# A change to a kernel

A Trainium2 kernel in Tile. Each change is traced through the code before it is run; then its result is given, and at the end why.

## The inputs

From the reference program:

~~~python
D_MODEL = 1024
BATCH = 1
SEQ = 512
DEPTH = 2
HEAD_DIM = 64
N_MEM_HEADS = 4
MEM_WIDTH = N_MEM_HEADS * HEAD_DIM
SEQ_WIDTH = D_MODEL - MEM_WIDTH
N_MEM = 256
ROPE_THETA = 10000.0
DSA_HEADS = SEQ_WIDTH // HEAD_DIM
IDX_HEADS = 8
IDX_DIM = 64
DSA_MAX_TOPK = 256
SPARSE_Q_BLOCK = 32
GLA_HEADS = 4
GLA_DV = SEQ_WIDTH // GLA_HEADS
GLA_DK = GLA_DV // 2
GLA_GATE_RANK = 16
GLA_TAU = 16.0
GLA_CHUNK = 64
N_GROUPS = 4
EXPERTS_PER_GROUP = 8
EXPERT_TOPK = 2
EXPERT_FF = 256
ALPHA = (2 * DEPTH) ** 0.25
BETA = (8 * DEPTH) ** -0.25
LN_EPS = 1e-5
RMS_EPS = 1e-6
N_DSA_LAYERS = (DEPTH + 1) // 2
N_GLA_LAYERS = DEPTH // 2
DSA_SPLITS = [SEQ_WIDTH, SEQ_WIDTH, SEQ_WIDTH, IDX_HEADS * IDX_DIM, IDX_DIM, IDX_HEADS, MEM_WIDTH]
GLA_SPLITS = [GLA_HEADS * GLA_DK, GLA_HEADS * GLA_DK, SEQ_WIDTH, SEQ_WIDTH, GLA_GATE_RANK, MEM_WIDTH]
DSA_IN_WIDTH = sum(DSA_SPLITS)
GLA_IN_WIDTH = sum(GLA_SPLITS)
kernel_name = "hybrid_dsa_gla_memory_hmoe_deepnorm"
~~~

The reference program's inputs, by name, type and shape:

~~~text
x: float32 [1, 512, 1024]
mem: float32 [1, 256, 1024]
positions: int32 [1, 512]
dsa_w_in: float32 [1, 1024, 3144]
dsa_idx_k_g: float32 [1, 64]
dsa_idx_k_b: float32 [1, 64]
gla_w_in: float32 [1, 1024, 2576]
gla_w_gate: float32 [1, 16, 384]
gla_b_gate: float32 [1, 384]
gla_norm_g: float32 [1, 192]
w_mem_kv: float32 [2, 1024, 512]
w_out: float32 [2, 1024, 1024]
ln1_g: float32 [2, 1024]
ln1_b: float32 [2, 1024]
ln2_g: float32 [2, 1024]
ln2_b: float32 [2, 1024]
moe_w_group: float32 [2, 1024, 4]
moe_b_group: float32 [2, 4]
moe_w_router: float32 [2, 4, 1024, 8]
moe_b_router: float32 [2, 4, 8]
moe_w13: float32 [2, 4, 8, 1024, 512]
moe_w2: float32 [2, 4, 8, 256, 1024]
~~~

## The kernel

This version passes the check below. Parts that the changes do not touch are left out, as marked.

~~~python
import itertools
import math
from contextlib import ExitStack, contextmanager, nullcontext
import numpy as np
import concourse.bass as bass
import concourse.tile as tile
from concourse import mybir
from concourse._compat import with_exitstack
F32 = mybir.dt.float32
F32R = mybir.dt.float32r
BF16 = mybir.dt.bfloat16
I32 = mybir.dt.int32
# ... lines 13 to 16 left out
S = 512
NT = S // P
D = 1024
KD = D // P
# ... lines 21 to 28 left out
NE = 32
FF = 256
CAP = 64
QE = 4
# ... lines 33 to 105 left out
class Block:
# ... lines 107 to 118 left out
    def free(self):
        self.arena.put(self)
class Arena:
# ... lines 122 to 131 left out
    def get(self, n, low=False):
# ... lines 133 to 135 left out
        for lo, hi in zip(edge[::2], edge[1::2]):
            for i in sorted({*range(lo, hi - u + 1, u), *range(hi - u, lo - 1, -u)}):
# ... lines 138 to 140 left out
        if best is None:
            raise MemoryError(f"{n} of {self.room()} free")
# ... lines 143 to 162 left out
class Ring:
    def __init__(self, arena, n, count):
        self.blocks = arena.many(count, n)
    def next(self):
        self.blocks.append(self.blocks.pop(0))
        return self.blocks[-1]
    def free(self, n=None):
        for _ in range(n or len(self.blocks)):
            self.blocks.pop(0).free()
# ... lines 172 to 196 left out
class Trunk:
# ... lines 198 to 207 left out
        self.ar = Arena(self.nc, ARENA)
# ... lines 209 to 242 left out
    def split(self, raw, hi, lo, eng=None):
        self.nc.scalar.activation(hi, raw, AF.Copy)
        (eng or self.nc.vector).tensor_sub(lo, raw, hi.bitcast(F32))
    def split_piece(self, view, n, q, kp=2, to=None):
        if not to and self.place in INPL:
# ... lines 248 to 250 left out
        hi, lo = to or (self.ar.get(kp * n), self.ar.get(kp * n))
        self.split(raw.v(kp * n), hi.v(kp * n, dt=F32R), lo.v(kp * n, dt=F32R))
        raw.free()
        return hi, lo, n, kp
    def split_later(self, view, n, q, kp):
        raw = self.ar.get(kp * n)
        self.nc.sync.dma_start(raw.v(kp, n), view[:, kp * q:kp * (q + 1), :])
        def rest():
            hi = self.ar.get(kp * n)
            self.split(raw.v(kp * n), hi.v(kp * n, dt=F32R), raw.v(kp * n, dt=F32R))
            return hi, raw, n, kp
# ... lines 262 to 264 left out
    def piece(self, pieces, k, c0=0, c1=None):
        hi, lo, n, kp = pieces[k // pieces[0][3]]
        at = (k % kp) * n + c0
        w = (n if c1 is None else c1) - c0
        return hi.v(w, dt=F32R, at=at), lo.v(w, dt=F32R, at=at)
    def free_pieces(self, pieces):
        for hi, lo, _, _ in pieces:
            hi.free()
            lo.free()
# ... lines 274 to 288 left out
        nc.vector.tensor_copy(self.before_b, self.c("before"))
# ... lines 290 to 306 left out
    def rope_tables(self):
# ... lines 308 to 344 left out
        tmp.free()
# ... lines 346 to 415 left out
    def attend_start(self):
        self.pr, self.pt = Ring(self.ar, 512, 3), Ring(self.ar, 512, 4)
    def attend_end(self):
        self.pr.free()
        self.pt.free()
# ... lines 421 to 511 left out
    def clear(self, Y, quarter):
# ... lines 513 to 516 left out
        zb.free()
    def dsa_layer(self, Y):
        nc, tc, ar = self.nc, self.tc, self.ar
# ... lines 520 to 544 left out
        qms, kds = Ring(ar, 256, 4), Ring(ar, P, 4)
# ... lines 546 to 574 left out
        for b in (kgb, qms, kds):
            b.free()
# ... lines 577 to 600 left out
        memory = self.mem_attention(qmT, kmT, vm, mix)
# ... lines 602 to 610 left out
        for half in range(2):
# ... lines 612 to 614 left out
            if half:
                run(choice)
                run(memory)
                for b in (self.rope_b, qiT_b, kiT_b, acc_b, qmT_b, kv_b):
                    b.free()
# ... lines 620 to 637 left out
        for b in (qT_b, kT_b, v_b, bias_b):
            b.free()
# ... lines 640 to 655 left out
    def post_mixer(self, layer, mix, xsrc, mixer):
        nc, ar, wk = self.nc, self.ar, self.wk
# ... lines 658 to 660 left out
        xb = ar.many(NT, D)
        for i in range(NT):
            nc.sync.dma_start(xb[i].v(D), xsrc[:, i, :])
        N = 256
        st = wk.tile([P, NT, D // N, 6], F32, name="lst", bufs=1)
        def project(c, i, w):
# ... lines 667 to 669 left out
            xa = xb[i].v(N, at=c * N)
            nc.vector.scalar_tensor_tensor(xa, xa, ALPHA, ps[:, :N], op0=OP.mult, op1=OP.add)
            nc.vector.bn_stats(st[:, i, c, :], xa)
        def norm(i):
            x = xb[i].v(D)
# ... lines 675 to 681 left out
        def turn(i):
            x = xb[i].v(D)
# ... lines 684 to 690 left out
        def logits(i):
            x, xT = xb[i].v(D), xTs[i]
# ... lines 693 to 696 left out
            self.copy_act(hi[i], x)
            nc.gpsimd.tensor_sub(lo[i], x, hi[i].bitcast(F32))
# ... lines 699 to 727 left out
        for c in range(done, NC):
# ... lines 729 to 739 left out
            hb, hi, lo = [], [], [b.v(D, dt=F32R) for b in xb]
            self.prefetch(layer)
            with self.in_order():
                for i in range(NT + 3):
                    if i < NT:
                        project(c, i, w)
                        norm(i)
                        for b in mix.tiles[i]:
                            b.free()
                        hb.append(ar.get(D))
                        hi.append(hb[i].v(D, dt=F32R))
# ... lines 751 to 759 left out
        for h, l in mix.cols.values():
            h.free()
            l.free()
        return xb, hb, hi, lo
# ... lines 764 to 915 left out
    def expert_hidden(self, xe, e4, w13):
        nc, wk = self.nc, self.wk
        h = self.mm([P, 512])
        for k in range(KD):
            w = w13(k)
            for c in range(2):
                nc.tensor.matmul(h[c * CAP:(c + 1) * CAP, 0:256], xe[k][:, e4 * CAP:(e4 + 1) * CAP],
                                 w[:, c * 256:(c + 1) * 256], start=(k == 0), stop=(k == KD - 1))
        sa = wk.tile([P, P], F32, name="sa")
        nc.scalar.activation(sa, h[:, 0:P], AF.Silu)
        nc.vector.tensor_mul(sa, sa, h[:, P:2 * P])
        t = self.transposes([sa])
        aT = wk.tile([P, P], F32, name="aT", bufs=3)
        nc.vector.tensor_copy(aT, t[:, 0, :])
        return aT
    def gather(self, q, hi, lo, meanwhile=()):
        nc, wk = self.nc, self.wk
        W = QE * CAP
        oh = wk.tile([P, NT, W], F32R, name="oh", bufs=1)
        for i, n in ((0, 2), (2, 1), (3, 1)) if not q else ((0, 2), (2, 2)):
            ins = nc.vector.tensor_tensor(oh[:, i:i + n].rearrange("p i (e c) -> p i e c", e=QE),
                                          self.c("iota")[:, None, None, 0:CAP].to_broadcast([P, n, QE, CAP]),
                                          self.slm[:, i:i + n, q * QE:(q + 1) * QE, None].to_broadcast([P, n, QE, CAP]),
                                          OP.is_equal)
        if meanwhile:
            with self.tc.issue_after(ins.ins):
                for f in meanwhile:
                    f()
        xe = [v[:, k] for v in (self.xe.next().v(KD // 2, W) for _ in range(2)) for k in range(KD // 2)]
        def products(k, tiles=range(NT)):
            for i in tiles:
                for part in (hi, lo):
                    nc.tensor.matmul(pss[k // 2][:, k % 2, :], part[i][:, k * P:(k + 1) * P], oh[:, i, :],
                                     start=(i == 0 and part is hi), stop=(i == NT - 1 and part is lo))
        pss = {}
        for k2 in range(KD // 2):
            if k2 not in pss:
                pss[k2] = self.mm([P, 2, W])
            ps = pss[k2]
            if q or k2 > 1:
                products(2 * k2)
                products(2 * k2 + 1)
            elif k2 == 0:
                pss[1] = self.mm([P, 2, W])
                for tiles in (range(NT - 1), (NT - 1,)):
                    products(0, tiles)
                    products(2, tiles)
                products(1)
                products(3)
            for kk in range(2):
                k = 2 * k2 + kk
                g, b = self.gT[:, 0, k:k + 1], self.gT[:, 1, k:k + 1]
                if kk:
                    nc.scalar.activation(xe[k], ps[:, kk, :], AF.Identity, bias=b, scale=g)
                else:
                    nc.vector.tensor_scalar(xe[k], ps[:, kk, :], g, b, op0=OP.mult, op1=OP.add)
        pi = self.pv([P, QE // 2, 2, 3])
        for j in range(QE // 2):
            e = q * QE + 2 * j
            for i in range(NT):
                nc.tensor.matmul(pi[:, j], oh[:, i, 2 * j * CAP:2 * (j + 1) * CAP], self.V[:, i, e:e + 2, :],
                                 start=(i == 0), stop=(i == NT - 1))
        val = self.sm.tile([P, QE // 2, 3], F32, name="val")
        for s in range(2):
            nc.vector.tensor_copy(val[s * CAP:(s + 1) * CAP], pi[s * CAP:(s + 1) * CAP, :, s, :])
        wt = self.sm.tile([P, QE // 2], F32, name="wts")
        nc.vector.tensor_add(wt, val[:, :, 1], val[:, :, 2])
        tmp = self.sm.tile([P, QE // 2], F32, name="slt")
        if q < NE // QE - UNG:
            nc.vector.tensor_scalar(tmp, val[:, :, 0], 0.5, 8192.0, op0=OP.is_lt, op1=OP.mult)
            idx = self.sm.tile([P, QE // 2], I32, name="idx")
            nc.vector.scalar_tensor_tensor(idx, val[:, :, 0], -1.0, tmp, op0=OP.add, op1=OP.add)
            return xe, wt, idx
        nc.vector.tensor_scalar(tmp, val[:, :, 0], S + 0.5, -float(S), op0=OP.is_gt, op1=OP.mult)
        nc.vector.tensor_add(tmp, tmp, val[:, :, 0])
        return xe, wt, tmp
    def moe(self, layer, hi, lo, hb, xb, Y, done):
        nc, wk, ar = self.nc, self.wk, self.ar
        NQ = NE // QE
        scat = []
        got, spread = self.gather(0, hi, lo, (self.routing_rows,)), []
        for q in range(NQ):
# ... lines 998 to 1015 stand in the diff
                    for s in range(2):
                        e4 = 2 * j + s
                        w = self.loaded.pop((layer, q * QE + e4))
                        aTs.append(self.expert_hidden(xe, e4, w[1].__getitem__))
                        ws.append(w)
                        for blk in w[0][0]:
                            blk.free()
                        if last and FILL == 0:
                            fill(2 * s)
                            fill(2 * s + 1)
# ... lines 1026 to 1031 stand in the diff
                if local:
                    yb = (ar.get(D), ar.get(D))
                    yh, yl = (b.v(D, dt=F32R) for b in yb)
                else:
                    ys = wk.tile([P, D], F32, name="ys", tag="ys")
                for c in range(2):
                    y = self.pv([P, 512])
                    for f in range(2):
                        for s in range(2):
                            nc.tensor.matmul(y[s * CAP:(s + 1) * CAP, :], aTs[s][:, f * CAP:(f + 1) * CAP],
                                             ws[s][2][2 * f + c], start=(f == 0), stop=(f == 1))
                    cs = slice(c * 512, (c + 1) * 512)
                    if local:
                        nc.scalar.activation(yh[:, cs], y, AF.Copy, scale=wt[:, j:j + 1])
                        nc.vector.scalar_tensor_tensor(yl[:, cs], y, wt[:, j:j + 1], yh[:, cs].bitcast(F32),
                                                       op0=OP.mult, op1=OP.subtract)
                    else:
                        nc.scalar.activation(ys[:, cs], y, AF.Copy, scale=wt[:, j:j + 1])
                for w in ws:
                    for blk in w[0][1]:
                        blk.free()
                if local:
                    ohb = ar.get(S)
                    oh = ohb.v(S, dt=F32R)
                    nc.vector.tensor_scalar(oh, self.c("iota"), idx[:, j:j + 1], None, op0=OP.is_equal)
                    spread.append((oh, yh, yl, (ohb, *yb)))
                    if q == NQ - 2 and j == 0:
                        continue
                    self.combine(layer, hb, spread, done if last else None)
                    for _, _, _, bs in spread:
                        for b in bs:
                            b.free()
                    spread = []
                    continue
                if (q, j) == OVF_AT:
                    self.overflow(layer, hi, lo, Y)
                st = nc.gpsimd.indirect_dma_start(
                    out=Y, out_offset=bass.IndirectOffsetOnAxis(ap=idx[:, j:j + 1], axis=0),
                    in_=ys, in_offset=None, bounds_check=2 * S - 1, oob_is_err=False)
                for s in scat:
                    self.tc.declare_no_dep(st.ins, s.ins, reason="rows of other slots")
                scat.append(st)
    def overflow(self, layer, hi, lo, Y):
        nc, tc, wk = self.nc, self.tc, self.wk
        bs = self.ar.many(2, 512)
        ob = self.ar.get(2048)
        count = nc.values_load(self.novf[0:1, 0:1], min_val=0, max_val=MAXBLK - 1)
        with tc.For_i(0, count, 1) as n:
            e = nc.values_load(self.ovf_e[0:1, bass.ds(n, 1)], engines=[mybir.EngineType.SP], min_val=0, max_val=NE - 1)
            pm = wk.tile([P, 3, NT], F32, name="opm", bufs=1)
            off = wk.tile([P, 1], F32, name="oof", bufs=1)
            nc.sync.dma_start(pm.rearrange("p a i -> p (a i)"), self.ovf_pm[bass.ds(e, 1)].rearrange("o p i -> p (o i)"))
            nc.sync.dma_start(off, self.ovf_off[0:1, bass.ds(n, 1)].to_broadcast([P, 1]))
            w13, w2 = (lambda k, src=src: self.load_rows(src, k, bs[k % 2])[0] for src in self.expert_rows(layer, e))
            nc.vector.tensor_scalar(pm[:, 0, :], pm[:, 0, :], off, None, op0=OP.subtract)
            oh = ob.v(NT, CAP)
            for i in range(NT):
                nc.vector.tensor_scalar(oh[:, i, :], self.c("iota")[:, 0:CAP], pm[:, 0, i:i + 1], None, op0=OP.is_equal)
            xe = [ob.v(CAP, at=256 + k * CAP) for k in range(KD)]
            ps = self.mm([P, KD, CAP])
            for k in range(KD):
                for i in range(NT):
                    for part in (hi, lo):
                        nc.tensor.matmul(ps[:, k, :], part[i].bitcast(F32)[:, k * P:(k + 1) * P], oh[:, i, :],
                                         start=(i == 0 and part is hi), stop=(i == NT - 1 and part is lo))
            for k in range(KD):
                nc.vector.tensor_scalar(xe[k], ps[:, k, :], self.gT[:, 0, k:k + 1], self.gT[:, 1, k:k + 1],
                                        op0=OP.mult, op1=OP.add)
            pi = self.pv([P, 512])
            for i in range(NT):
                nc.tensor.matmul(pi[:CAP, 0:2], oh[:, i, :], pm[:, 1:3, i], start=(i == 0), stop=(i == NT - 1))
            val = wk.tile([CAP, 2], F32, name="oval", bufs=1)
            nc.vector.tensor_copy(val, pi[:CAP, 0:2])
            big = wk.tile([CAP, 1], F32, name="obig", bufs=1)
            nc.vector.tensor_scalar(big, val[:, 0:1], 0.5, 8192.0, op0=OP.is_lt, op1=OP.mult)
            idx = wk.tile([CAP, 1], I32, name="oidx", bufs=1)
            nc.vector.scalar_tensor_tensor(idx, val[:, 0:1], -1.0, big, op0=OP.add, op1=OP.add)
            ys = wk.tile([P, D], F32, name="ys", tag="ys")
            aT = self.expert_hidden(xe, 0, w13)
            for c in range(2):
# ... lines 1112 to 1119 left out
        for blk in (*bs, ob):
            blk.free()
    def residual(self, layer, hb, xb):
        nc, ar = self.nc, self.ar
        gb = ar.get(D), ar.get(D)
        g, b = gb[0].v(D), gb[1].v(D)
        self.spread_norm("ln1_g", g)
        self.spread_norm("ln1_b", b)
        nc.gpsimd.tensor_scalar(b, b, ALPHA, None, op0=OP.mult)
        for i in range(NT):
            x = hb[i].v(D)
            nc.vector.tensor_add(x, hb[i].v(D, dt=F32R).bitcast(F32), xb[i].v(D, dt=F32R).bitcast(F32))
            nc.vector.scalar_tensor_tensor(x, x, ALPHA, g, op0=OP.mult, op1=OP.mult)
            nc.gpsimd.tensor_add(x, x, b)
        for blk in (*gb, *xb):
            blk.free()
    def read_back(self, Y, hb):
        nc, ar = self.nc, self.ar
# ... lines 1138 to 1141 left out
        def add(i):
            x, y = hb[i].v(D), yb[i].v(2, D)
# ... lines 1144 to 1151 left out
            if not YPE[i]:
                yb[i].free()
        self.yb = yb
        return add
    def combine(self, layer, hb, spread, done):
        nc, ar, sm = self.nc, self.ar, self.sm
        if done:
# ... lines 1159 to 1162 left out
            self.rows.free()
            sqb = ar.get(D)
        st = {}
        def add(i):
            x = hb[i].v(D)
# ... lines 1168 to 1179 left out
            if pe:
                self.yb[i].free()
# ... lines 1182 to 1243 left out
        for blk in (*hb, gb, sqb):
            blk.free()
    def gla_x(self):
        nc = self.nc
        xT = [(self.ar.get(4 * S), self.ar.get(4 * S), S, 4) for _ in range(2)]
        def fill(i, x2):
            for h in range(2):
                t = self.transposes([x2[:, (4 * h + j) * P:(4 * h + j + 1) * P] for j in range(4)])
                hi, lo = (b.v(4, S, dt=F32R)[:, :, i * P:(i + 1) * P] for b in xT[h][:2])
                self.copy_act(hi, t)
                nc.vector.tensor_sub(lo, t, hi.bitcast(F32))
        return xT, fill
    def gla_layer(self, x, kv, Y):
        nc, ar, wk = self.nc, self.ar, self.wk
# ... lines 1258 to 1294 left out
        az_b.free()
        a1T_b.free()
# ... lines 1297 to 1309 left out
        memory = self.mem_attention(qmT, kmT, vm, mix)
# ... lines 1311 to 1314 left out
        qmT_b.free()
        kv_b.free()
# ... lines 1317 to 1321 left out
        gt_b.free()
# ... lines 1323 to 1359 left out
        for b in (kT_b, qT_b, bT_b):
            b.free()
# ... lines 1362 to 1384 left out
        kl_b.free()
# ... lines 1386 to 1390 left out
    def gla_out(self, mix, atT, v, qb, st, sr, blocks):
# ... lines 1392 to 1430 left out
        for b in blocks:
            b.free()
    def gla_intra(self, kT, qT, bT, atT):
        nc, ar = self.nc, self.ar
        nc.gpsimd.memset(atT, 0.0)
        ad_b = ar.get(GH * NT * 32)
        ad = ad_b.v(GH * NT, 32)
        nc.gpsimd.memset(ad, 0.0)
        sizes = (64, 32, 16, 8, 4, 2, 1, 0)
        room = [ar.get(GH * S) for _ in range(IBUF)]
        def factors(li, B):
            f_b = room[li % IBUF]
            f = f_b.v(GH, S, parts=GDK)
            halves = lambda t: t.rearrange("p h (n u b) -> p (h n) u b", u=2, b=B)
            bv, fv, kv, qv = (halves(t) for t in (bT, f, kT, qT))
            n = GH * S // (2 * B)
            ref = bv[:, :, 0, B - 1:B].to_broadcast([GDK, n, B])
            nc.vector.tensor_sub(fv[:, :, 0, :], ref, bv[:, :, 0, :])
            nc.vector.tensor_sub(fv[:, :, 1, :], bv[:, :, 1, :], ref)
            nc.scalar.activation(f, f, AF.Exp)
            nc.gpsimd.tensor_mul(fv[:, :, 0, :], fv[:, :, 0, :], kv[:, :, 0, :])
            nc.vector.tensor_mul(fv[:, :, 1, :], fv[:, :, 1, :], qv[:, :, 1, :])
            return f
        def products(li, B, kk, qq):
            if B == 64:
                pps = [self.sc([64, 2, NT, 64]) for _ in range(2)]
                for h in range(GH):
                    for i in range(NT):
                        nc.tensor.matmul(pps[h // 2][:, h % 2, i, :], kk[:, h, i * P:i * P + 64],
                                         qq[:, h, i * P + 64:(i + 1) * P], start=True, stop=True)
                for a, pp in enumerate(pps):
                    nc.vector.tensor_copy(atT[0:64, 2 * a:2 * a + 2, :, 64:128], pp)
            elif B == 32:
                ps = self.sc([P, GH, NT, 32])
                for h in range(GH):
                    for i in range(NT):
                        for c in (0, 2):
                            o = i * P + c * 32
                            nc.tensor.matmul(ps[c * 32:(c + 1) * 32, h, i, :], kk[:, h, o:o + 32],
                                             qq[:, h, o + 32:o + 64], start=True, stop=True)
                for c in (0, 2):
                    nc.vector.tensor_copy(atT[c * 32:(c + 1) * 32, :, :, (c + 1) * 32:(c + 2) * 32],
                                          ps[c * 32:(c + 1) * 32])
            else:
                ps = self.sc([P, GH, NT, 32])
                for h in range(GH):
                    for i in range(NT):
                        for c in range(4):
                            o = i * P + c * 32
                            nc.tensor.matmul(ps[c * 32:(c + 1) * 32, h, i, :], kk[:, h, o:o + 32],
                                             qq[:, h, o:o + 32], start=True, stop=True)
                nc.vector.copy_predicated(ad, self.masks[:, li - 2, None, :].to_broadcast([P, GH * NT, 32]),
                                          ps.rearrange("p h i b -> p (h i) b"))
        waiting = []
        for li, B in enumerate(sizes):
            f = factors(li, B) if B else None
            waiting.append((li, B, kT if f is None else f, qT if f is None else f))
            if len(waiting) == IBUF:
                products(*waiting.pop(0))
            yield
        for w in waiting:
            products(*w)
            yield
        for b in room:
            b.free()
        for c in range(4):
            self.copy_act(atT[c * 32:(c + 1) * 32, :, :, c * 32:(c + 1) * 32].rearrange("p h i b -> p (h i) b"),
                          ad[c * 32:(c + 1) * 32])
        ad_b.free()
        self.dump("atT", atT)
    def run(self):
        nc = self.nc
        self.pools()
        self.nload, self.loaded = [0, 0], {}
        self.later, self.part = [], None
        xsrc = self.ins["x"].rearrange("(i p) d -> p i d", p=P)
        x2d = self.dram.tile([S, D], F32, name="x2d")
        Y = [self.dram.tile([2 * S, D], F32, name="Y", tag=f"Y{layer}") for layer in range(2)]
        self.place = 0
        with self.phase("dsa"):
            mix, mixer = self.dsa_layer(Y[0])
# ... lines 1512 to 1518 stand in the diff
                return
            with self.phase(f"moe{layer}"):
                if layer:
                    def done(i, x):
                        nc.scalar.dma_start(self.out[i * P:(i + 1) * P, :], x)
                else:
                    def done(i, x):
                        if not i:
                            self.next = self.gla_x()
                        self.next[1](i, x)
                        nc.scalar.dma_start(x2d[i * P:(i + 1) * P, :], x)
                self.moe(layer, hi, lo, hb, xb, Y[layer], done)
            if self.stop == f"x2_{layer}":
                return
            if layer == 0:
                self.place = 1
                with self.phase("gla"):
                    mix, mixer = self.gla_layer(self.next[0], self.kv, Y[1])
                xsrc = x2d.rearrange("(i p) d -> p i d", p=P)
@with_exitstack
def trunk_kernel(ctx: ExitStack, tc: tile.TileContext, ins, out, dbg=None, stop=None):
    Trunk(ctx, tc, ins, out, dbg, stop).run()
def layout(inp):
    f = lambda a: np.ascontiguousarray(a)
    g = {k: np.asarray(v) for k, v in inp.items()}
    x, mem = g["x"][0], g["mem"][0]
    r = {
        "x": f(x),
        "xT": f(x.T.reshape(KD, P, S).transpose(1, 0, 2)),
        "memT": f(mem.T.reshape(KD, P, NMEM).transpose(1, 0, 2)),
        "pos": f(g["positions"][0].reshape(NT, P).T),
        "consts": f(CONSTS),
    }
    for n in ("dsa_w_in", "dsa_idx_k_g", "dsa_idx_k_b", "gla_w_in", "gla_norm_g", "w_mem_kv", "w_out",
              "ln1_g", "ln1_b", "ln2_g", "ln2_b"):
        r[n] = f(g[n])
    r["ln1T"] = f(np.stack([g["ln1_g"], g["ln1_b"]], 1).reshape(2, 2, KD, P).transpose(0, 3, 1, 2))
    r["wg"] = f(np.concatenate([g["gla_w_gate"][0], g["gla_b_gate"]], 0))
    wr = np.concatenate([g["moe_w_group"], g["moe_w_router"].transpose(0, 2, 1, 3).reshape(2, D, NE)], 2)
    r["wr"] = f(wr.reshape(2, KD, P, 36).transpose(0, 2, 1, 3))
    r["br"] = f(np.concatenate([g["moe_b_group"], g["moe_b_router"].reshape(2, NE)], 1))
    w13 = g["moe_w13"].reshape(2, NE, KD, P, 2, 2, P)
    r["w13"] = f(w13.transpose(0, 1, 3, 2, 5, 4, 6).reshape(2, NE, P, KD, 512))
    r["w2"] = f(g["moe_w2"].reshape(2, NE, 2, P, D).transpose(0, 1, 3, 2, 4))
    return r
def build(nc, arrays, dbg_shapes=None, stop=None):
    ins = {n: nc.dram_tensor("in_" + n, a.shape, mybir.dt.from_np(a.dtype), kind="ExternalInput").ap()
           for n, a in arrays.items()}
    out = nc.dram_tensor("out_0_dram", (S, D), F32, kind="ExternalOutput").ap()
    dbg = {n: nc.dram_tensor("dbg_" + n, s, F32, kind="ExternalOutput").ap() for n, s in (dbg_shapes or {}).items()}
    with tile.TileContext(nc) as tc:
        trunk_kernel(tc, ins, out, dbg, stop)
def kernel(**inputs):
    import concourse.bacc as bacc
    from concourse.bass_utils import run_bass_kernel_spmd
    nc = bacc.Bacc("TRN2", target_bir_lowering=False, num_devices=1)
    arrays = layout(inputs)
    build(nc, arrays)
    r = run_bass_kernel_spmd(nc, [{"in_" + n: a for n, a in arrays.items()}], core_ids=[0])
    return r.results[0]["out_0_dram"].reshape(1, S, D)
~~~

## The check

Each version is built for the chip and then run in the instruction-level simulator with its race detector on. The run must end, and the outputs must be finite and agree with the reference within bounds. A version can fail by a data race, a semaphore race, a deadlock, NaN or inf, wrong values, a read of memory that it has not written, or a refusal by the build. The simulator fills memory that was never written with NaN and refuses most reads of bytes that still belong to an earlier tile. Tile gives a tile its slot at its first write; tiles of one tag take their slots in the order in which the code first writes them, while other ready work may be reordered; a deadlock over slots is found when the kernel is built. The race detector takes semaphore waits and drains, with what follows from them, as order. Queue order serves between TensorE's matmuls and transposes, except in the row-tile case below; on another engine it does not order a compute instruction's write after an earlier compute instruction's read, whatever the distance. It also counts as data races, when nothing orders them, two engines on one PSUM bank and 32-partition quadrant, reads included; two matmuls from different row tiles of one tiling mode into one bank and quadrant; and two Pool instructions in which different Q7 cores both read or both write the same 16 partitions, the cores being counted from each operand's start partition. A wait on an engine's compute instruction covers its earlier compute instructions. Most reads of SBUF or PSUM bytes last written under another tensor's name are refused, padding included.

## Change 1, to the kernel above

~~~diff
--- before.py
+++ after.py
@@ -998,18 +998,12 @@
             xe, wt, idx = got
             for j in range(QE // 2):
                 aTs, ws = [], []
-                if j == 1 and q + 1 < NQ:
-                    got = self.gather(q + 1, hi, lo)
                 if (q, j) == KV_AT and not layer and not KV1A:
                     self.kv = run(self.mem_kv(1))
                 if (q, j) == LIST_AT:
                     self.overflow_list()
-                if q == NQ - 1 and j == 0:
-                    self.xe.free(2)
                 late = j == 1 and q + 2 == NQ
                 self.prefetch(layer, *([D, D] if late else KEEP.get((q, j), ())))
-                if late:
-                    self.residual(layer, hb, xb)
                 last = q == NQ - 1 and j == QE // 2 - 1
                 fill = self.read_back(Y, hb) if last else None
                 with self.in_order() if last and FPIN else nullcontext():
@@ -1026,6 +1020,10 @@
                     if last and FILL == 1:
                         for i in range(NT):
                             fill(i)
+                if j == 1 and q + 1 < NQ:
+                    got = self.gather(q + 1, hi, lo)
+                if late:
+                    self.residual(layer, hb, xb)
                 if last:
                     self.xe.free()
                 local = q >= NQ - UNG
@@ -1512,7 +1510,7 @@
         for layer in range(2):
             with self.phase(f"post{layer}"):
                 xb, hb, hi, lo = self.post_mixer(layer, mix, xsrc, mixer)
-                self.xe = Ring(self.ar, D, 4)
+                self.xe = Ring(self.ar, D, 2)
                 self.load_norms(layer)
                 self.prefetch(layer)
             if self.stop == f"route{layer}":
~~~

### Trace

1. The diff, in order.
 - Hunk 1, in `moe`: removes the early `got = self.gather(q + 1, hi, lo)` at j == 1, removes `self.xe.free(2)` at q == NQ - 1, j == 0, and removes the early `self.residual(layer, hb, xb)`.
 - Hunk 2: puts the gather and the residual after the expert loop of the pair, before `if last: self.xe.free()` and before the second product.
 - Hunk 3, in `run`: `Ring(self.ar, D, 4)` becomes `Ring(self.ar, D, 2)`. Buffers: the arena blocks of `xe`, tags `oh`, `val`, `wts`, `slt`, `idx`, and the PSUM tiles of `mm` and `pv`.

2. Ring rotation. `next` pops index 0, appends it, and returns it. `gather` calls it twice, so with two blocks A, B each gather uses A, B. A block holds D = 1024 columns, and `v(KD // 2, W)` is 4 * 256 = 1024, an exact fit. Gather 0 fills A, B before the loop; gather 1 writes A, B again.

3. Does gather q+1 overwrite `xe` while quarter q still needs it? Quarter q reads `xe[k][:, e4 * CAP:(e4 + 1) * CAP]` only in `expert_hidden`, with e4 = 0, 1 at j = 0 and 2, 3 at j = 1. After the move, the gather at j == 1 follows both calls for e4 = 2, 3. All reads of quarter q are traced before the writes. If each `v()` is a view of tracked memory, the write waits for the matmuls. How Block.v makes a tile is left out; the ring in the four-block form also rewrote blocks after two quarters, so reuse through `next` already depends on the same mechanism.

4. The names `xe, wt, idx`. They are unpacked from `got` at the top of the q loop, and the moved call rebinds only `got`. The second product at j = 1 after the move uses `wt[:, j:j + 1]` and `idx[:, j:j + 1]` of quarter q, while gather q+1 has already been traced and has allocated new `wts` and `idx`. Before the change the gather also preceded these reads, by more code. With one slot of these tags the earlier form would already have had the next `wts` written ahead of a read of the old one; the relation of gather q+1 to the j = 1 reads of `wt` is the same now. The number of bufs of `sm` is left out, but the first-write order of `wts` against these reads is unchanged.

5. Other tags between the old and the new place. `sa` and `aT` (bufs=3) are written in `expert_hidden`; the two `aT` of j = 1 are now written before the gather and read after it. `gather` writes no `aT` and no `sa`. `oh` has bufs=1: its readers are matmuls of the preceding gather, all earlier in the code. PSUM: `mm` tiles `h` are consumed by `Silu` and `tensor_mul` inside `expert_hidden`; the gather's `pss` are consumed inside the gather. No `mm` or `pv` tile is held across the moved call: `y` is made afterwards. No slot cycle follows.

6. Is `in_order` concerned? The gather is guarded by q + 1 < NQ and `last` needs q = NQ - 1, so the two never meet; the same goes for `late`, q = NQ - 2 = 6 with NQ = 8.

7. `residual` at q = 6, j = 1. It overwrites `hb` in place: `x = hb[i].v(D)`, and frees `xb`, which hold `lo`. `hi` is a view of `hb`. The last reader of hi and lo before the residual is gather 7, which at q = 6 is called immediately before it in the new order, and before it in the old order too. Overflow also reads hi and lo, at `OVF_AT`, whose value is left out. It sits in the scatter branch, after the residual's new place in the same trip; that branch needs q < NQ - UNG. The old residual also preceded it in that trip, so an overflow at (6, 1) would have failed already.

8. Arena order. Formerly `residual` at (6, 1) freed gb and four or so xb blocks before the pair; now it frees them after `expert_hidden`. `self.prefetch(layer, *([D, D] if late else ...))` passes reserves D, D for residual's two `ar.get(D)`; it still runs earlier. Between it and the residual only `expert_hidden` and frees of `w[0][0]` run, none takes arena space on the printed lines. Lines 1026 onward, in the second hunk, hold the fill, the moved gather and `residual` itself. So the two blocks of D remain.

9. Is freed xe space missed by someone? Old: four blocks, two freed at (7, 0), two at `last`. New: two blocks, freed by `self.xe.free()` at last; `free` pops both, `n or len` = 2. At (7, 0) the arena has the same 2 blocks of xe occupied as before, and earlier it has 2 * D more free. At (7, 0), xe of quarter 7 is in A, B, live until e4 = 3 at (7, 1), and freed after. In the old form `free(2)` popped the oldest pair, the idle one. Occupancy after matches.

10. More free space changes `prefetch`, which fills what is free: more experts loaded earlier, with the residual's space guarded by the D, D argument. The `local` gets (`yb`, `ohb`) at q >= NQ - UNG follow the residual, which frees xb. Does fragmentation arise? Placement is by a search with `best`, on lines left out, so exact placement cannot be formed, a residual doubt.

11. Forecast: riskiest access is gather q+1 writing A, B that quarter q read; the matmuls of e4 = 2, 3 are traced first, so that dependency closes it. A space refusal by a shifted arena layout is the remaining risk. A pass is expected.

Verdict before the run: it passes the check (chance of passing: 77 in 100).

### Result

The version passed the check.

## Why change 1 passed

A near version read memory that it had not written, or went out of bounds:

~~~text
RuntimeError: Attempt to read data for sbuf tensor blk274_4052 (id: 769) accessed memory that's potentially conflicting with
  - blk421_6355 (line 131, id: 1060)
~~~

From that version to this one:

~~~diff
--- before.py
+++ after.py
@@ -1005,6 +1005,4 @@
                 late = j == 1 and q + 2 == NQ
                 self.prefetch(layer, *([D, D] if late else KEEP.get((q, j), ())))
-                if late:
-                    self.residual(layer, hb, xb)
                 last = q == NQ - 1 and j == QE // 2 - 1
                 fill = self.read_back(Y, hb) if last else None
@@ -1025,4 +1023,6 @@
                 if j == 1 and q + 1 < NQ:
                     got = self.gather(q + 1, hi, lo)
+                if late:
+                    self.residual(layer, hb, xb)
                 if last:
                     self.xe.free()
~~~

The place most easily broken is the order of the moved gather and `self.residual(layer, hb, xb)`. `residual` writes `hb` in place (`x = hb[i].v(D)`) and ends with `for blk in (*gb, *xb): blk.free()`. `gather(q + 1, hi, lo)` reads both: `hi` is `hb[i].v(D, dt=F32R)`, `lo` is `b.v(D, dt=F32R) for b in xb`.

In this version both calls stand after the pair's expert loop, the gather first, so at (6, 1) gather 7 has been traced with its reads of `hi` and `lo` before the residual renames `hb` and releases `xb`.

In the near version the residual stayed before the expert loop while the gather stood after it. Gather 7 then read the old names over bytes that already belonged to newer tiles. The message fits: a read of `blk274_4052` conflicts with the later `blk421_6355`. Which of `hi` or `lo` the block is, and who took its bytes, is not printed.

The rule comes from the check: most reads of bytes last written under another tensor's name are refused. The smaller ring holds because `expert_hidden` for e4 = 2 and 3 is traced before the gather rewrites the two blocks.

On a chip. No chip run of this version is shown, and a pass in the simulator leaves that open.

The trace in hindsight. Step 7 decided it: gather 7 is the reader of `hi` and `lo` placed "immediately before" the residual. Step 3's "the four-block form also rewrote blocks after two quarters" is true: four blocks at two per gather mean gather q+2 rewrites quarter q's, after quarter q's last read. Step 8, "none takes arena space on the printed lines", and step 10's fragmentation doubt rest on left-out lines; the pass settles that the build found space. Step 3's view mechanism and step 4's `sm` bufs also rest on left-out lines. Step 8 is false where it says that between the prefetch and the residual "only `expert_hidden` and frees of `w[0][0]` run": the moved gather 7 runs there too, as step 7 says, though on the printed lines it only reuses ring blocks through `self.xe.next()` and gets no new arena block.

To carry over. When a call that overwrites and frees blocks in place is moved together with another reader of those blocks, check that every read under the old names is still written before the overwrite and the free.
